# A change to a kernel

A Trainium2 kernel in raw Bass. Each change is traced through the code before it is run; then its result is given, and at the end why.

## The inputs

From the reference program:

~~~python
D_MODEL = 1024
BATCH = 1
SEQ = 256
DEPTH = 2
CTX_LEN = 256
GRID_W = 64
EPS = 1e-6
MLSTM_HEADS = 4
MLSTM_HEAD_DIM = D_MODEL // 8
MLSTM_WIDTH = MLSTM_HEADS * MLSTM_HEAD_DIM
MLSTM_CHUNK = 128
FORGET_BIAS = 4.0
SGU_GROUPS = 4
SGU_WIDTH = D_MODEL // 4
SGU_CHUNK = 128
CONV_WIDTH = D_MODEL // 4
CONV_K = 31
MIX_WIDTH = MLSTM_WIDTH + SGU_WIDTH + CONV_WIDTH
FFN_HIDDEN = int(math.ceil(8 * D_MODEL / 3 / 256)) * 256
Q_OFF = 0
K_OFF = MLSTM_WIDTH
V_OFF = 2 * MLSTM_WIDTH
O_OFF = 3 * MLSTM_WIDTH
GATE_OFF = 4 * MLSTM_WIDTH
SGU_OFF = GATE_OFF + 4 * MLSTM_HEADS
CONV_OFF = SGU_OFF + 2 * SGU_WIDTH
IN_COLS = CONV_OFF + 2 * CONV_WIDTH
HEAD_DIM = 64
N_HEADS = D_MODEL // HEAD_DIM
HEADS_A = N_HEADS // 2
HEADS_B = N_HEADS - HEADS_A
GQA_GROUP = 4
KV_A = HEADS_A // GQA_GROUP
KV_B = HEADS_B // GQA_GROUP
WINDOW = 128
Q_BLOCK = 128
HEADS_C = D_MODEL // (2 * HEAD_DIM)
FFN_HIDDEN_2 = ((8 * D_MODEL // 3 + 255) // 256) * 256
ROPE_THETA = 10000.0
NEG_INF = -1e30
def setup_inputs(seed=0):
    out = dict(first_inputs(seed))
    for name, value in second_inputs(seed + 1).items():
        if name != "x":
            out[name + "_2"] = value
    return out
def setup_inputs(seed=0):
    import zlib
    import numpy as np
    out = dict(_drawn_inputs(seed))
    spreads = {}
    factors = {'norm1_g': 5.265,
     'mlstm_g': 8.0,
     'sgu_ln_g': 8.0,
     'sgu_ln_b': 8.0,
     'sgu_b': 8.0,
     'conv_b': 8.0,
     'conv_ln_g': 8.0,
     'conv_ln_b': 8.0,
     'norm2_g': 6.511,
     'final_g': 2.76,
     'norm_mix_w_2': 8.0,
     'norm_ffn_w_2': 6.717,
     'ev_qn_a_2': 8.0,
     'ev_kn_a_2': 8.0,
     'ev_qn_b_2': 8.0,
     'ev_kn_b_2': 8.0,
     'ev_sink_a_2': 8.0,
     'od_qn_2': 8.0,
     'od_kn_2': 8.0,
     'od_lq1_2': 64.0,
     'od_lk1_2': 64.0,
     'od_lq2_2': 4.819,
     'od_lk2_2': 53.261,
     'od_subln_2': 64.0}
    for name, (base, spread) in spreads.items():
        noise = np.random.default_rng([zlib.crc32(name.encode()), seed]).standard_normal(out[name].shape)
        drawn = base * np.exp(spread * noise) if base else spread * noise
        out[name] = __import__('jax').numpy.asarray(drawn.astype(out[name].dtype))
    for name, factor in factors.items():
        out[name] = (out[name] * factor).astype(out[name].dtype)
    return out
~~~

## The kernel

This version passes the check below. Parts that the changes do not touch are left out, as marked.

~~~python
import math
import numpy as np
import concourse.bass as bass
from concourse import mybir
from concourse.alu_op_type import AluOpType as ALU
F32 = mybir.dt.float32
F32R = mybir.dt.float32r
ACT = mybir.ActivationFunctionType
AX = mybir.AxisListType
P = 128
D = 1024
KD = D // P
SEQ = 256
TOK = 2 * SEQ
TC = TOK // P
X, C = slice(0, SEQ), slice(SEQ, TOK)
EPS = 1e-6
GRID_W = 64
# ... lines 19 to 30 left out
B_MOD, N1, N2 = 0, 48, 56
B_QKVO, B_SC, M_G, SL_G, SL_B, C_B, CL_G, CL_B, B_GATE = 64, 80, 88, 92, 94, 96, 98, 100, 102
QN_A, KN_A, QN_B, KN_B, SUB, SINK = 64, 65, 66, 67, 68, 69
FINAL_G = 32
G_TAB, CW_TAB, L_TAB = 0, 1, (2, 3, 4, 5)
# ... lines 36 to 40 left out
GROUPS, PAIRS, LINKS = 4, 6, 6
ODD_TILES = tuple(8 * part + 2 * i + t for i in range(4) for part in (1, 0, 2) for t in range(2))
ODD_NORMED = tuple(e for e in range(24) if ODD_TILES[e] < 16)
STEPS = ((2, 3, 0, 1), (3, 2, 1, 0))
# ... lines 45 to 51 stand in the diff
        self.sem, self.begin, n = nc.alloc_semaphore(name), {}, 0
        for part, count in parts:
            self.begin[part] = n
            self.begin[part, "end"] = n = n + count
    def at(self, part, i):
        return self.sem, self.begin[part] + i + 1
    def end(self, part):
        return self.sem, self.begin[part, "end"]
# ... lines 60 to 63 left out
class Plan:
# ... lines 65 to 70 left out
    def items(self):
        A = self.A
        self.item, self.proj, self.outp, self.gu, self.down = [], {}, {}, {}, {}
        def add(*a):
            self.item.append(Item(*a))
            return len(self.item) - 1
        for L in range(4):
# ... lines 78 to 97 left out
    def schedule(self):
        self.mod_steps, self.mod_turn, self.mod_end = {}, {}, {}
# ... lines 100 to 102 left out
        for L, down0, down1 in ((0, range(0, 8, 2), range(6)), (2, (0, 4), ())):
            if L == 2:
                places += [(("mlstm", 1, e), self.proj[1][-1]) for e in range(1, 9)]
                places += [(("proj", 2, e), self.proj[2][e // 2]) for e in range(4, 12)]
            places += [(("hidden", L, f), self.gu[L, f // 2][1]) for f in range(12)]
            places += [(("down", L, 0, f), self.down[L, 0][f]) for f in down0]
            places += [(("hidden", L, f), self.gu[L, f // 2][1]) for f in range(12, 22)]
            places += [(("down", L, 1, f), self.down[L, 1][f]) for f in down1]
        assert len(places) == 4 * 3 * KD
        for s, (place, g) in enumerate(places):
            self.mod_steps.setdefault(place, []).append(s)
            if s + SIDES < len(places) and s + SIDES >= KD:
                before = g + 6 if g >= 0 else 2
                self.load_before.setdefault(before, []).append(s + SIDES)
            if s % KD == KD - 1:
                self.mod_end[place] = s // KD
        turns = [("proj", 0, 13), ("proj", 0, 23), ("hidden", 0, 8), ("down", 0, 0, 7), ("hidden", 0, 20), ("down", 0, 1, 6),
                 ("mlstm", 1, 9), ("out", 2, 0), ("hidden", 2, 8), ("hidden", 2, 14), ("down", 2, 1, 0)]
        for third, place in enumerate(turns):
            self.mod_turn[place] = third + 1
    def memory(self):
        nc = self.nc
        def sb(name, *shape):
            return nc.alloc_sbuf_tensor(name, list(shape), F32)
        self.ident, self.mean_d, self.mean_c = sb("ident", P, P), sb("mean_over_d", P, P), sb("mean_over_256", P, P)
# ... lines 128 to 130 left out
        self.eps = sb("eps", P, 1)
        self.zrow, self.orow = sb("zeros_row", 64, P), sb("ones_row", 64, P)
        self.xT = sb("xT", P, KD, TOK)
        self.ring = sb("weight_slots", P, SLOTS, SLOT)
        self.w_high = nc.alloc_sbuf_tensor("weights_high", [P, 2, SLOT], F32R)
        self.w_low = nc.alloc_sbuf_tensor("weights_low", [P, 2, SLOT], F32R)
        self.cols = sb("parameter_columns", P, 6, P)
        self.mods = sb("modulation", P, 4, 2, 48)
# ... lines 139 to 144 stand in the diff
        self.side = sb("modulation_slots", P, SIDES, THIRD)
        self.decay = sb("state_decay", P, 2, TC, HEADS)
        self.carried_m, self.minus_end_m = sb("carried_maximum", 64, 5), sb("minus_maximum_at_end", 64, 4)
        at = nc.alloc_sbuf_tensor_at
        room = nc.sbuf_base + (-nc.sbuf_base) % 64
        sb("rows_of_a_block", P, 4 * (2 * P + P) + 2 * KD * 16 + 16)
# ... lines 151 to 166 left out
        self.scr = at("scratch", [P, SCR], F32, offset=scr_at)
        self.h_high = at("input_high", [P, KD, TOK], F32R, offset=scr_at + 2048 * 4)
        self.h_low = at("input_low", [P, KD, TOK], F32R, offset=scr_at + (2048 + KD * TOK) * 4)
        self.bank = [nc.alloc_psum_tensor(f"bank{b}", [P, 512], F32) for b in range(8)]
# ... lines 171 to 220 left out
    def column(self, table, at, n=1):
        return self.cols[:, table, at:at + n]
    def even_key(self, a, kv, half):
        ps = slice(64 * half, 64 * half + 64)
# ... lines 225 to 232 stand in the diff
    def signals(self):
        nc = self.nc
        def S(name, *parts):
            return Signal(nc, name, parts)
        layers = range(4)
        self.vectors_in, self.columns_in = S("conditions_loaded", (0, 16)), S("columns_loaded", (0, 32))
        self.inputs_in = [nc.alloc_semaphore(f"input_{name}_loaded") for name in ("x", "ctx")]
        self.tables_in, self.context_in = S("tables_loaded", (0, 11 * 16)), S("next_context_loaded", (0, 16))
        self.slot_filled = [nc.alloc_semaphore(f"weight_slot_filled{s}") for s in range(SLOTS)]
        self.side_filled = [nc.alloc_semaphore(f"modulation_slot_filled{s}") for s in range(SIDES)]
# ... lines 243 to 254 stand in the diff
        self.first_squared = S("first_squares_made", *((p, KD) for p in halves))
        self.squared = S("squares_made", *((p, KD * kinds[p]) for p in order))
        self.square_joined, self.square_added = S("squares_joined", *((p, (KD - 2) * n) for p, n in kinds.items())), S(
            "squares_added", *kinds.items())
        self.final_var = S("final_variances", (0, 2))
        self.root = S("rstd_steps", *((p, 2) for p in [
            "first", ("out", 0), ("ffn", 0), ("out", 1), "context", ("ffn", 1), "final", ("out", 2), ("ffn", 2), ("out", 3)]))
        normed = [x for L in layers for x in (
            (("mix", L), 16), (("ffn", L), KD * (N_OUT[L] // SEQ)))]
        self.norm_t, self.norm_high, self.norm_low = S("inputs_scaled", *normed), S("inputs_high", *normed), S("inputs_low", *normed)
# ... lines 265 to 317 left out
def sync_program(m, sp):
    def step(s):
        third, k = divmod(s, KD)
# ... lines 321 to 326 stand in the diff
        it = m.item[g]
        if g >= SLOTS:
            sp.wait_ge(*m.low_made.at(0, 2 * (g - SLOTS) + 1))
        s = g % SLOTS
        sp.dma_start(m.ring[:, s, 0:it.k * it.c].rearrange("p (k c) -> p k c", k=it.k), it.src).then_inc(m.slot_filled[s], 16)
# ... lines 332 to 345 stand in the diff
def pool_program(m, pool):
    yT = m.yT
    def join_squares(place, t, squared, kinds=1):
        for k in range(1, KD - 1):
            for q in range(kinds):
                i, n = kinds * k + q, kinds * (k - 2) + q
                o = m.sq_sum[:, q, t]
                pool.wait_ge(*squared.at(place, i))
                if k > 1:
                    pool.wait_ge(*m.square_joined.at(place, n))
                pool.tensor_tensor(o, yT[:, 2 + q, t] if k == 1 else o, yT[:, 2 + i % 4, t], ALU.add).then_inc(m.square_joined.sem, 1)
    for half, t in enumerate((X, C)):
        join_squares(("first", half), t, m.first_squared)
    for L in range(4):
        n = slice(0, N_OUT[L])
        if L < 2:
            pool.wait_ge(*m.tile_done.at(0, m.item[m.proj[L][-1]].last_tile))
# ... lines 363 to 369 left out
def tensor_program(m, pe):
    bank, ident, xT, yT, big = m.bank, m.ident, m.xT, m.yT, m.big
    h_high, h_low = m.h_high, m.h_low
    def mm(o, w, r, start, stop, shared=False):
        return pe.matmul(o, w, r, start=start, stop=stop, skip_group_check=shared)
    def mm3(o, w, x, start, stop):
        mm(o, w[0], x[0], start, False)
        mm(o, w[0], x[1], False, False)
        return mm(o, w[1], x[0], False, stop)
    def turn(o, a):
        return pe.transpose(o, a, ident[0:a.shape[0], 0:a.shape[0]])
    def weights(g, half):
        pe.wait_ge(*m.low_made.at(0, 2 * g + half))
    def mod_step(s):
        third, k = divmod(s, KD)
        pe.wait_ge(m.side_filled[s % SIDES], 16 * (s // SIDES + 1))
# ... lines 386 to 402 stand in the diff
        for s in m.mod_steps.get(place, ()):
            mod_step(s)
    def add_squares(place, t, squared=m.squared, banks=(7,)):
        n = len(banks)
        pe.wait_ge(*m.square_joined.end(place))
        for q, b in enumerate(banks):
            mm(bank[b][:, t], m.mean_d[:, :], m.sq_sum[:, q, t], True, False)
        for q, b in enumerate(banks):
            i = n * (KD - 1) + q
            pe.wait_ge(*squared.at(place, i))
            mm(bank[b][:, t], m.mean_d[:, :], yT[:, 2 + i % 4, t], False, True).then_inc(m.square_added.sem, 1)
# ... lines 414 to 421 stand in the diff
                pe.wait_ge(*ready(k))
            hi, lo = m.parts(items[j])
            for t in range(2):
                c = slice(t * P, (t + 1) * P)
                i = mm3(bank[place(j, t)][:, 0:n[j]], (hi[:, k, c], lo[:, k, c]), (h_high[:, k, 0:n[j]], h_low[:, k, 0:n[j]]), k == 0,
                        k == KD - 1)
# ... lines 428 to 434 stand in the diff
        g, t = m.proj[L][e // 2], e % 2
        hi, lo = m.parts(g)
        c = slice(t * P, (t + 1) * P)
        pe.wait_ge(*m.projected.at(L, e - 4 if e in (4, 5) else e - banks))
        for k in range(KD):
            if t == 0 and k in (0, KD // 2):
                weights(g, k // (KD // 2))
            i = mm3(bank[e % banks][:, 0:n], (hi[:, k, c], lo[:, k, c]), (h_high[:, k, 0:n], h_low[:, k, 0:n]), k == 0, k == KD - 1)
        i.then_inc(m.tile_done.sem, 1)
        modulate("proj", L, e)
# ... lines 445 to 455 stand in the diff
        for e in range(16):
            projected_tile(L, 8 + e, TOK if 4 <= e < 12 else n)
            if e == 7:
                gate_columns(L)
            elif e == 8:
                decays(L)
            elif 9 <= e <= 10:
# ... lines 463 to 479 left out
    def layer_norm_sums(L, which, part, n):
# ... lines 481 to 492 left out
        else:
            for j in range(2):
                pe.wait_ge(*m.ln_s.at(L, 6 * which + j))
# ... lines 496 to 586 left out
    def mixer_out(L):
        n = N_OUT[L]
        per = n // SEQ
# ... lines 590 to 605 left out
    def hidden(L, pairs):
        n = N_OUT[L]
        per = n // SEQ
# ... lines 609 to 630 left out
    def down(L, part):
        n, nk, tile0 = N_OUT[L], (12, 10)[part], 12 * part
        per = n // SEQ
# ... lines 634 to 692 left out
        for half in range(2):
# ... lines 694 to 714 left out
        for half in range(2):
# ... lines 716 to 730 left out
    def even_product(s):
# ... lines 732 to 735 left out
        first, last = i in (0, 4), i in (3, 5)
# ... lines 737 to 739 left out
        for half in range(2):
            o = slice(64 * half, 64 * half + 64)
            mm(num[o, :], m.ev_v[:, a, c, 64 * kv:64 * kv + 64], m.PT[:, s % 3, half, :], first, last, shared=True)
        for half in range(2):
# ... lines 744 to 773 left out
                    pe.wait_ge(*m.rotated.at(L, 3 * (2 + (e - 7) // 3) + 2))
                even_scores(0, e - 7)
    def even_mixer(L):
# ... lines 777 to 783 stand in the diff
        n = GROUPS * LINKS
        for s in range(n + 1):
            g, i = divmod(s, LINKS)
# ... lines 787 to 803 left out
    def odd_head_sums(i):
# ... lines 805 to 808 left out
        mm(bank[5 + i % 2][:, 0:n], m.halves[:, :], m.od_sq[:, i % 2, 0:n], True, True).then_inc(m.head_sum.sem, 1)
    def odd_swap(i):
# ... lines 811 to 813 left out
        mm(bank[7][:, X], m.swap[:, :], big[:, ODD_TILES[ODD_NORMED[i]], X], True, True).then_inc(m.swapped.sem, 1)
# ... lines 815 to 856 left out
    def odd_sum(h):
# ... lines 858 to 860 left out
        mm(bank[5 + 2 * (h % 2)][:, :], m.mean_d[:, :], m.od_pre[h % 2], True, True).then_inc(m.odd_sum.sem, 1)
    def sub_mean(h):
# ... lines 863 to 866 left out
        mm(bank[2][q:q + 32, 0:SEQ], m.mean_d[:, 0:32], m.sub_sq[:, h % 2, :], True, True).then_inc(m.sub_mean.sem, 1)
# ... lines 868 to 904 left out
    def odd_mixer(L):
# ... lines 906 to 910 left out
        for s in range(20):
# ... lines 912 to 926 left out
                    pe.wait_ge(*m.odd_low.end(0))
                sub_mean((s - 5) // 2)
            if s in (13, 15):
# ... lines 930 to 943 stand in the diff
        mixer_out(L)
        feed_forward(L)
    even_mixer(2)
# ... lines 947 to 951 left out
def vector_program(m, dve):
    bank, xT, yT, big, cols, rs = m.bank, m.xT, m.yT, m.big, m.cols, m.rs
    tt, ts, stt, column = dve.tensor_tensor, dve.tensor_scalar, dve.scalar_tensor_tensor, m.column
    def muladd(o, a, s, b, op0=ALU.mult, op1=ALU.add):
        return stt(out=o, in0=a, scalar=s, in1=b, op0=op0, op1=op1)
# ... lines 957 to 963 left out
    def next_weights(g):
        if g + 1 < len(m.item):
            low_weights(g + 1)
    def coming_weights(L, e):
        if e in (0, 2):
            next_weights(m.proj[L][1 + e // 2])
        elif e >= 6 and e % 2 == 0:
# ... lines 971 to 986 stand in the diff
    def normed(which, L, n, place, second, also=None, halves=range(1, 2)):
        part, per = (("mix", "ffn")[which], L), n // SEQ
# ... lines 989 to 995 stand in the diff
            dve.wait_ge(*m.norm_high.at(part, i))
            muladd(m.h_low[:, k, t], m.t_[:, k % 2, t], m.mods[:, L, v, 24 * which + k:24 * which + k + 1],
                   m.h_high[:, k, t].bitcast(F32), ALU.add, ALU.subtract).then_inc(m.norm_low.sem, 1)
        for i in range(KD * per):
            k, v = i // per, i % per
# ... lines 1001 to 1006 stand in the diff
            if i == 2 * per - 1:
                low_weights(second, halves)
        for i in range((KD - 1) * per, KD * per):
            low(i)
    def rest_of_parameters():
        dve.wait_ge(*m.tables_in.end(0))
        dve.wait_ge(*m.columns_in.end(0))
# ... lines 1014 to 1017 left out
        for n in range(2):
# ... lines 1019 to 1022 left out
            dve.tensor_reduce(m.lams[:, n:n + 1], m.lamv[:, 4, :], AX.X, ALU.add).then_inc(m.params_v.sem, 1)
# ... lines 1024 to 1027 left out
    def gate_weights(L):
        dve.memset(m.gate_w, 0.0).then_inc(m.gate_w_set.sem, 1)
        dve.wait_ge(*m.gate_w_set.at(L, 0))
        dve.wait_ge(*m.tables_in.end(0))
# ... lines 1032 to 1038 left out
    def log_forget(L):
        dve.wait_ge(*m.gate_act.end(L))
        muladd(m.lf, m.lf, 0.0, m.r2[0:64, :], ALU.min, ALU.subtract).then_inc(m.gate_row.sem, 1)
        dve.memset(m.carried_m[:, 0:1], 0.0).then_inc(m.gate_row.sem, 1)
    def cumulated(L, chunks):
        if chunks[0] == 0:
            dve.wait_ge(*m.gate_row.at(L, 0))
        for c in chunks:
            for d in range(2):
                dve.tensor_tensor_scan(span(m.b_, c, d), m.orow[32 * d:32 * d + 32, :], span(m.lf, c, d), 0.0, ALU.mult,
                                       ALU.add).then_inc(m.gate_row.sem, 1)
    def maxima(L, steps):
# ... lines 1051 to 1054 left out
        for s in steps:
            if s:
                dve.wait_ge(*m.gate_row.at(L, 11 + 6 * s - 1))
            for d in range(2):
# ... lines 1059 to 1065 left out
                tt(m.carried_m[p_, s + 1:s + 2], m.M_[p_, end:end + 1], m.b_[p_, end:end + 1], ALU.add).then_inc(m.gate_row.sem, 1)
        if steps[-1] == 3:
            tt(m.r2[0:64, :], m.b_, m.M_, ALU.add).then_inc(m.gate_row.sem, 1)
# ... lines 1069 to 1075 left out
    def layer_norm(L, which, part, n):
        x = m.co if which else big[:, SV_T:SV_T + 2, :]
        gain = column(L_TAB[L], (SL_G, CL_G)[which], 2)
        if part == 0:
            dve.wait_ge(*m.ln_mean.at(L, which))
            for j in range(2):
                tt(x[:, j, 0:n], x[:, j, 0:n], bank[6][:, 0:n], ALU.subtract).then_inc(m.ln_v.sem, 1)
        else:
            dve.wait_ge(*m.ln_s.at(L, 6 * which + 3))
            for j in range(2):
                muladd(x[:, j, 0:n], x[:, j, 0:n], gain[:, j:j + 1], m.ln_r[:, 0:n], ALU.mult, ALU.mult).then_inc(m.ln_v.sem, 1)
    def spatial_gating(L, j, n):
# ... lines 1088 to 1090 left out
        tt(y_.rearrange("p (c q) -> p c q", c=nch), ps.rearrange("p (c q) -> p c q", c=nch),
           m.sgu_bb[:, L, j, :].unsqueeze(1).to_broadcast([P, nch, P]), ALU.add).then_inc(m.sgu_out.sem, 1)
        dve.wait_ge(*m.sgu_out.at(L, 2 * j))
        tt(y_, y_, big[:, U_T + j, 0:n], ALU.mult).then_inc(m.sgu_out.sem, 1)
    def conv_taps(L):
# ... lines 1096 to 1098 left out
        rows = SEQ // GRID_W
# ... lines 1100 to 1108 left out
        out, n, before = [], 2, [1] * len(chains_)
# ... lines 1110 to 1125 left out
        for o, i_, t, before, at in taps:
# ... lines 1127 to 1165 left out
    def mlstm(L):
# ... lines 1167 to 1201 left out
        def output_of(e, h, d):
# ... lines 1203 to 1224 left out
            else:
                tt(m.hb[:, 0:nch, :], num, rb, ALU.mult).then_inc(m.normal.sem, 1)
                dve.wait_ge(*m.normal.at(L, 3 * h + 1))
                tt(Hh, Hh, m.hb[:, 0:nch, :], ALU.add).then_inc(m.normal.sem, 1)
# ... lines 1229 to 1242 left out
        dve.tensor_reduce(m.post_ms[:, 0:N], m.post_sq[:, 0:N, :], AX.X, ALU.add).then_inc(m.post_v.sem, 1)
        dve.wait_ge(*m.post_s.end(L))
        tt(Hv, Hv, m.post_ms[:, 0:N].unsqueeze(2).to_broadcast([P, N, HD]), ALU.mult).then_inc(m.post_v.sem, 1)
        for j in range(HEADS):
            dve.wait_ge(*m.post_turned.at(L, j))
            muladd(yT[:, j, 0:n], bank[j][:, 0:n], column(L_TAB[L], M_G + j), big[:, O_T + j, 0:n], ALU.mult, ALU.mult).then_inc(m.y_made.sem, 1)
# ... lines 1249 to 1253 left out
    def add_gated(part, f, b, L, gate, n):
        for v in range(n // SEQ):
            t = slice(v * SEQ, (v + 1) * SEQ)
# ... lines 1257 to 1263 stand in the diff
                next_weights(g)
            dve.wait_ge(*m.tile_done.at(0, m.item[g].first_tile + e % 2))
            add_gated(("out", L), e, bank[e % 4], L, 16, n)
            modulate("out", L, e)
            if e == KD - 2 and L in (0, 2):
                gains(L, 1)
        low_weights(m.gu[L, 0][1], range(1))
    def hidden(L, pairs):
        n = N_OUT[L]
        for p in pairs:
# ... lines 1274 to 1277 left out
            for t in range(2):
# ... lines 1279 to 1281 left out
                dve.wait_ge(*m.tile_done.at(0, m.item[up].first_tile + t))
# ... lines 1283 to 1286 left out
    def down(L, part):
        for f in range(KD):
            g = m.down[L, part][f]
            next_weights(g)
            dve.wait_ge(*m.tile_done.at(0, m.item[g].last_tile))
            add_gated(("down", L, part), f, bank[f % 4], L, 40, N_OUT[L])
            modulate("down", L, part, f)
            if part and f == KD - 2 and L < 3:
                gains(L + 1, 0)
                if L == 1:
                    dve.wait_ge(*m.gains.at(2, 0))
                    tt(m.coef[:, 0, 0, :], m.coef[:, 0, 0, :], column(G_TAB, FINAL_G, KD), ALU.mult).then_inc(m.gains.sem, 1)
# ... lines 1299 to 1311 left out
    def even_scaled(i, L=2):
# ... lines 1313 to 1315 left out
        muladd(big[:, tile, :], big[:, tile, :], gain, m.ev_r[:, i % 3, :], ALU.mult, ALU.mult).then_inc(m.head_scaled.sem, 1)
    def even_rotated(i, L=2):
        xx, t1 = big[:, EVEN_TILES[EVEN_NORMED[i]], X], m.ev_t1[:, i % 2, :]
        dve.wait_ge(*m.swapped.at(L, i))
        tt(t1, bank[7][:, X], m.sin[:, :], ALU.mult).then_inc(m.rotated.sem, 1)
        tt(xx, xx, m.cos[:, :], ALU.mult).then_inc(m.rotated.sem, 1)
        dve.wait_ge(*m.rotated.at(L, 3 * i + 1))
        tt(xx, xx, t1, ALU.add).then_inc(m.rotated.sem, 1)
# ... lines 1324 to 1328 left out
        for half in range(2):
# ... lines 1330 to 1336 left out
    def even_shift(g):
# ... lines 1338 to 1341 left out
        if a == 0:
            sinks = m.nsinks[:, 4 * kv:4 * kv + 4].unsqueeze(1).to_broadcast([P, TC, 4])
            muladd(m.least, m.maxima, -1.0, sinks, ALU.mult, ALU.min).then_inc(m.even_shift.sem, 1)
# ... lines 1345 to 1347 left out
        dve.tensor_copy(m.shift.rearrange("p b (r j) -> p b r j", r=4)[:, :, :, 0:4],
                        m.least.unsqueeze(2).to_broadcast([P, TC, 4, 4])).then_inc(m.even_shift.sem, 1)
# ... lines 1350 to 1359 left out
    def even_cut(n, L=2):
# ... lines 1361 to 1384 left out
    def even_mixer(L):
# ... lines 1386 to 1393 left out
        for at in (0, 64):
            rows = slice(at, at + 36)
# ... lines 1396 to 1417 left out
    def odd_scaled(i, L=3):
# ... lines 1419 to 1423 left out
    def odd_rotated(i, L=3):
# ... lines 1425 to 1465 left out
    def odd_joined(h):
# ... lines 1467 to 1469 left out
        muladd(m.od_o[:, h, :], m.od_rec[:, C], m.lams[:, 5:6], m.od_rec[:, X]).then_inc(m.odd_join.sem, 1)
# ... lines 1471 to 1473 left out
    def sub_norm(b):
# ... lines 1475 to 1479 left out
        ts(ok, ps, 3.4028235e38 * 2.0 ** -80 / D, 2.0 ** -40, ALU.is_le, ALU.mult).then_inc(m.sub_v.sem, 1)
        ts(ms, ps, D / P, EPS * 2.0 ** -80, ALU.mult, ALU.add).then_inc(m.sub_v.sem, 1)
# ... lines 1482 to 1487 left out
    def odd_normalised(u, L=3):
# ... lines 1489 to 1493 left out
        for h in (2 * u, 2 * u + 1):
            dve.wait_ge(*m.y_high.at(L, h))
            tt(m.h_low[:, h, X], m.od_o[:, h, :], m.h_high[:, h, X].bitcast(F32), ALU.subtract).then_inc(m.y_low.sem, 1)
# ... lines 1497 to 1514 left out
    def odd_mixer(L):
        normed(0, L, TOK, ("ffn", 2), m.proj[L][1])
        dve.memset(m.od_shift, 0.0).then_inc(m.odd_set.sem, 1)
        ts(m.lams[:, 6:7], column(L_TAB[L], SUB), 1.0 - LAM_INIT, None, ALU.mult).then_inc(m.odd_set.sem, 1)
# ... lines 1519 to 1541 left out
    for t, value in ((m.mean_d, 1.0 / D), (m.mean_c, 1.0 / 256), (m.eps, EPS), (m.zrow, 0.0), (m.orow, 1.0), (m.cvec, 0.0),
                     (m.evac_scale, 1.0)):
        dve.memset(t[tuple([slice(None)] * len(t.shape))], value).then_inc(m.consts.sem, 1)
    dve.wait_ge(*m.consts.at(0, 6))
    dve.memset(m.evac_scale[:, K_T:K_T + 4], HD ** -0.5).then_inc(m.consts.sem, 1)
    for half, t in enumerate((X, C)):
        dve.wait_ge(m.inputs_in[half], 16)
        for k in range(KD):
            if k >= 4:
                dve.wait_ge(*m.square_joined.at(("first", half), max(0, k - 5)))
# ... lines 1552 to 1559 stand in the diff
        cut_y(L)
        mixer_out(L)
        feed_forward(L)
    even_mixer(2)
# ... lines 1564 to 1568 left out
def scalar_program(m, act):
    bank, xT, yT, big, cols, rs = m.bank, m.xT, m.yT, m.big, m.cols, m.rs
    F, column = act.activation, m.column
    def ln_exp_tables():
        act.preload_act_table_set("natural_log_exp_and_others")
    def high_weights(g, halves=range(2)):
# ... lines 1575 to 1577 left out
        if g >= 2:
            act.wait_ge(*m.tile_done.at(0, m.item[g - 2].last_tile))
        for q in halves:
            c = slice(q * w // 2, (q + 1) * w // 2)
            F(m.w_high[:, g % 2, c], m.ring[:, g % SLOTS, c], ACT.Copy).then_inc(m.high_made.sem, 1)
    def next_weights(g):
        if g + 1 < len(m.item):
            high_weights(g + 1)
    def condition(blk):
        for v in range(2):
            F(m.cvec[:, :, v], column(G_TAB, 16 * blk + 8 * v, KD), ACT.Silu).then_inc(m.conditions.sem, 1)
    def modulate(*place):
        if place not in m.mod_end:
# ... lines 1591 to 1597 stand in the diff
        if k >= 4:
            act.wait_ge(*m.square_joined.at(place, max(0, k - 5)))
        F(yT[:, 2 + k % 4, t], xT[:, k, t], ACT.Square).then_inc(m.squared.sem, 1)
    def two_squares(f):
        for q in range(2):
# ... lines 1603 to 1605 left out
            F(yT[:, 2 + i % 4, X], xT[:, f, X], ACT.Square, scale=column(G_TAB, FINAL_G + f) if q else 1.0).then_inc(m.squared.sem, 1)
    def final_roots():
        act.wait_ge(*m.final_var.end(0))
        F(rs[:, X], rs[:, X], ACT.Ln).then_inc(m.root.sem, 1)
        act.wait_ge(*m.root.at(("ffn", 1), 0))
        F(rs[:, X], rs[:, X], ACT.Exp, scale=-0.5).then_inc(m.root.sem, 1)
    def final_root():
        F(m.final_r, bank[7][:, X], ACT.Ln, bias=m.eps[:, :]).then_inc(m.root.sem, 1)
        act.wait_ge(*m.root.at("final", 0))
        F(m.final_r, m.final_r, ACT.Exp, scale=-0.5).then_inc(m.root.sem, 1)
    def rstd(place, t, b=7):
        if place != "first":
            act.wait_ge(*m.square_added.end(place))
        F(rs[:, t], bank[b][:, t], ACT.Ln, bias=m.eps[:, :]).then_inc(m.root.sem, 1)
        act.wait_ge(*m.root.at(place, 0))
        F(rs[:, t], rs[:, t], ACT.Exp, scale=-0.5).then_inc(m.root.sem, 1)
# ... lines 1622 to 1633 stand in the diff
            if i == per - 1:
                high_weights(second, halves)
    def gate_activations(L):
        ln_exp_tables()
        g_, a, bias = m.r1[0:64, :], m.r2[0:64, :], column(L_TAB[L], B_GATE)
        act.wait_ge(*m.gates_done.end(L))
        F(g_, bank[7][0:64, :], ACT.Identity, bias=bias[0:64, :]).then_inc(m.gate_act.sem, 1)
        F(m.lf, bank[7][64:P, :], ACT.Identity, bias=bias[64:P, :]).then_inc(m.gate_act.sem, 1)
# ... lines 1642 to 1644 left out
        F(a, a, ACT.Exp, scale=-1.0).then_inc(m.gate_act.sem, 1)
        act.wait_ge(*m.gate_act.at(L, 3))
        F(a, a, ACT.Ln, bias=m.orow[:, 0:1]).then_inc(m.gate_act.sem, 1)
    def row_exponents(L, steps):
# ... lines 1649 to 1651 left out
        for s in steps:
            for d in range(2):
                c = STEPS[d][s]
                p_, t, q_ = slice(32 * d, 32 * d + 32), slice(c * P, (c + 1) * P), slice(64 + 32 * d, 96 + 32 * d)
                F(m.r1[q_, t], m.M_[p_, t], ACT.Exp, scale=-1.0, bias=m.carried_m[p_, s:s + 1]).then_inc(m.row_exp.sem, 1)
                F(m.r2[q_, t], m.r1[p_, t], ACT.Exp, scale=1.0, bias=m.minus_end_m[p_, s:s + 1]).then_inc(m.row_exp.sem, 1)
# ... lines 1658 to 1661 left out
    def layer_norm(L, which, part, n):
# ... lines 1663 to 1665 left out
        if part == 0:
            for j in range(2):
                act.wait_ge(*m.ln_v.at(L, 4 * which + j))
                F(sq[:, j, 0:n], x[:, j, 0:n], ACT.Square).then_inc(m.ln_s.sem, 1)
        elif part == 1:
            ln_exp_tables()
            act.wait_ge(*m.ln_var.at(L, which))
            F(m.ln_r[:, 0:n], bank[7][:, 0:n], ACT.Ln, bias=m.eps[:, :]).then_inc(m.ln_s.sem, 1)
            act.wait_ge(*m.ln_s.at(L, base + 2))
            F(m.ln_r[:, 0:n], m.ln_r[:, 0:n], ACT.Exp, scale=-0.5).then_inc(m.ln_s.sem, 1)
        else:
            bias = column(L_TAB[L], (SL_B, CL_B)[which], 2)
            for j in range(2):
                act.wait_ge(*m.ln_v.at(L, 4 * which + 2 + j))
                o = yT[:, 6 + j, 0:n] if which else x[:, j, 0:n]
                F(o, x[:, j, 0:n], ACT.Silu if which else ACT.Identity, bias=bias[:, j:j + 1]).then_inc(m.ln_s.sem, 1)
    def sgu_tokens(L, j, n):
        nch = n // P
        act.wait_ge(*m.sgu_turned.at(L, j))
        F(m.sgu_tm[:, j, 0:nch, :], bank[6][:, 0:n].rearrange("p (c q) -> p c q", c=nch), ACT.Copy).then_inc(m.sgu_tokens.sem, 1)
    def projected_tile(L, e, f, o, n, banks=4, **k):
        act.wait_ge(*m.tile_done.at(0, m.item[m.proj[L][e // 2]].first_tile + e % 2))
        F(o, bank[e if e < 4 else e % banks][:, 0:n], f, **k).then_inc(m.projected.sem, 1)
    def mlstm_projection(L):
        n, tab = N_OUT[L], L_TAB[L]
        normed(0, L, TOK, m.proj[L][1], range(2) if L == 0 else range(1, 2))
        if L == 1:
            act.wait_ge(*m.norm_low.end(("mix", 1)))
            act.dma_start(xT[:, :, C], m.A["p_ctx_2"]).then_inc(m.context_in.sem, 16)
        for e in range(24):
            if e < 8:
# ... lines 1697 to 1704 left out
                elif e == 3:
                    act.wait_ge(*m.gate_w_set.at(L, 4))
                    F(m.gate_high[:, :, :], m.gate_w, ACT.Copy).then_inc(m.gate_w_high.sem, 1)
# ... lines 1708 to 1750 left out
        F(ms, ms, ACT.Ln, bias=m.eps[:, :], scale=1.0 / HD).then_inc(m.post_s.sem, 1)
        act.wait_ge(*m.post_s.at(L, 4))
        F(ms, ms, ACT.Exp, scale=-0.5).then_inc(m.post_s.sem, 1)
# ... lines 1754 to 1793 left out
    def down(L, part, after=None):
# ... lines 1795 to 1821 left out
    def even_root(i, L=2):
# ... lines 1823 to 1828 left out
        F(r, r, ACT.Exp, scale=-0.5).then_inc(m.head_root.sem, 1)
    def spread_keys(a, L=2):
        act.wait_ge(*m.rotated.at(L, 3 * a + 2))
        for half in range(2):
# ... lines 1833 to 1838 left out
        for half in range(2):
            F(m.PT[:, s % 3, half, :], bank[half][:, :], ACT.Exp, scale=SCALE).then_inc(m.even_exp.sem, 1)
    def even_shift_rows(g):
        act.wait_ge(*m.even_turned.at(0, g))
        F(m.shift_rows[:, g % 2, :], bank[2][:, :], ACT.Copy).then_inc(m.shift_high.sem, 1)
        if g < 2:
            F(m.sink_rows[0:4, g, :], bank[2][0:4, :], ACT.Exp, scale=SCALE,
              bias=column(L_TAB[2], SINK + g)[0:4]).then_inc(m.even_sink.sem, 1)
# ... lines 1847 to 1853 left out
        F(m.rec, m.rec, ACT.Exp, scale=-1.0).then_inc(m.even_rec.sem, 1)
    def even_cut(n, L=2):
# ... lines 1856 to 1891 left out
    def odd_root(i, L=3):
# ... lines 1893 to 1897 left out
        F(r, bank[5 + i % 2][:, 0:n], ACT.Ln, bias=m.eps[:, :]).then_inc(m.head_root.sem, 1)
        act.wait_ge(*m.head_root.at(L, 2 * i))
        F(r, r, ACT.Exp, scale=-0.5).then_inc(m.head_root.sem, 1)
    def odd_shift_rows(i):
        act.wait_ge(*m.odd_turned.at(0, i))
        F(m.odd_rows[:, i, :], bank[2][:, X], ACT.Copy).then_inc(m.odd_high.sem, 1)
# ... lines 1904 to 1926 left out
    def odd_reciprocal(h):
# ... lines 1928 to 1930 left out
        F(m.od_rec, bank[5 + 2 * (h % 2)][:, :], ACT.Ln, scale=float(D)).then_inc(m.odd_rec.sem, 1)
        act.wait_ge(*m.odd_rec.at(0, 2 * h))
        F(m.od_rec, m.od_rec, ACT.Exp, scale=-1.0).then_inc(m.odd_rec.sem, 1)
# ... lines 1934 to 1941 left out
    def odd_cut(u):
        for h in (2 * u, 2 * u + 1):
            act.wait_ge(*m.odd_y.at(0, h))
            F(m.h_high[:, h, X], m.od_o[:, h, :], ACT.Copy).then_inc(m.y_high.sem, 1)
# ... lines 1946 to 1966 left out
    act.dma_start(cols[:, 0, :], m.A["p_columns"][:, 0, :]).then_inc(m.vectors_in.sem, 16)
    act.dma_start(xT[:, :, X], m.A["p_x"]).then_inc(m.inputs_in[0], 16)
    act.wait_ge(*m.vectors_in.end(0))
    act.wait_ge(*m.consts.at(0, 5))
    condition(0)
    act.dma_start(xT[:, :, C], m.A["p_ctx"]).then_inc(m.inputs_in[1], 16)
    act.dma_start(m.ident[:, :], m.A["k_ident"]).then_inc(m.columns_in.sem, 16)
    act.dma_start(cols[:, 1:6, :], m.A["p_columns"][:, 1:6, :]).then_inc(m.columns_in.sem, 16)
    ln_exp_tables()
    act.wait_ge(*m.square_added.end(("first", 0)))
# ... lines 1977 to 1983 stand in the diff
        cut_y(L)
        mixer_out(L)
        feed_forward(L)
# ... lines 1987 to 2025 left out
def packed(inputs):
    i = inputs
    f = np.float32
    rows = np.zeros((6, P, P), f)
# ... lines 2030 to 2032 left out
    for at, a in ((0, i["c"]), (8, i["c_ctx"]), (16, i["c_2"]), (24, i["c_ctx_2"]), (FINAL_G, i["final_g"])):
# ... lines 2034 to 2037 left out
        for at, a in ((B_MOD, i["b_mod"]), (N1, i["norm1_g"]), (N2, i["norm2_g"]), (M_G, i["mlstm_g"]), (SL_G, i["sgu_ln_g"]),
                      (SL_B, i["sgu_ln_b"]), (C_B, i["conv_b"]), (CL_G, i["conv_ln_g"]), (CL_B, i["conv_ln_b"])):
# ... lines 2040 to 2045 left out
        for at, a in ((B_MOD, i["mod_b_2"]), (N1, i["norm_mix_w_2"]), (N2, i["norm_ffn_w_2"])):
            put(t, at, a[l])
    for t, at, a in ((4, QN_A, "ev_qn_a_2"), (4, KN_A, "ev_kn_a_2"), (4, QN_B, "ev_qn_b_2"), (4, KN_B, "ev_kn_b_2"),
                     (5, QN_A, "od_qn_2"), (5, KN_A, "od_kn_2")):
# ... lines 2050 to 2078 left out
~~~

## The check

Each version is built for the chip and then run in the instruction-level simulator with its race detector on. The run must end, and the outputs must be finite and agree with the reference within bounds. A version can fail by a data race, a semaphore race, a deadlock, NaN or inf, wrong values, a read of memory that it has not written, or a refusal by the build. The simulator fills memory that was never written with NaN and refuses most reads of bytes that still belong to an earlier tile. The race detector takes semaphore waits and drains, with what follows from them, as order. Queue order serves between TensorE's matmuls and transposes, except in the row-tile case below; on another engine it does not order a compute instruction's write after an earlier compute instruction's read, whatever the distance. It also counts as data races, when nothing orders them, two engines on one PSUM bank and 32-partition quadrant, reads included; two matmuls from different row tiles of one tiling mode into one bank and quadrant; and two Pool instructions in which different Q7 cores both read or both write the same 16 partitions, the cores being counted from each operand's start partition. A wait on an engine's compute instruction covers its earlier compute instructions. Most reads of SBUF or PSUM bytes last written under another tensor's name are refused, padding included.

## Change 1, to the kernel above

~~~diff
--- before.py
+++ after.py
@@ -45,7 +45,9 @@
 G_, W_, E_, KW_ = (0, 0), (0, 64), (1, 0), (1, 64)
 FIRST = tuple((j, k) for k in range(KD) for j, k in (((0, k), (1, k // 2)) if k % 2 == 0 else ((0, k),))) + tuple(
     (1, k) for k in range(KD // 2, KD))
+FIRST_LOADED = tuple((j, k) for k in range(KD - 2) for j in range(2)) + ((0, KD - 2), (0, KD - 1), (1, KD - 2), (1, KD - 1))
 THIRD = 2048
+PAIRS_OF_ROWS = KD // 2
 SIDES = 2
 class Signal:
     def __init__(self, nc, name, parts):
@@ -139,6 +141,7 @@
         self.coef = sb("norm_gains", P, 2, 2, KD)
         self.cvec = sb("condition_vectors", P, KD, 32)
         self.evac_scale = sb("projection_scales", P, 16)
+        self.summed = sb("sum_of_parts", P, 2)
         self.sinks, self.nsinks = sb("sinks", P, 8), sb("minus_sinks", P, 8)
         self.lams = sb("lambda", P, 8)
         self.rs = sb("rstd", P, TOK)
@@ -225,8 +228,10 @@
         return self.big[ps, (4, 10)[a], :] if half == kv else self.kd[ps, a, :]
     def mod_bank(self, third):
         return self.bank[(4, 5, 4, 5, 4, 5, 4, 4, 4, 5, 4, 5)[third]]
-    def mod_rows(self, third):
-        return self.scr[:, 0:TOK] if third == 0 else self.rs[:, :]
+    def pair_rows(self, i):
+        return self.scr[:, i % 2 * TOK:(i % 2 + 1) * TOK]
+    def third_at(self, third):
+        return third + PAIRS_OF_ROWS - 1
     def parts(self, g):
         it = self.item[g]
         return [w[:, g % 2, 0:it.k * it.c].rearrange("p (k c) -> p k c", k=it.k) for w in (self.w_high, self.w_low)]
@@ -243,12 +248,13 @@
         self.stored = nc.alloc_semaphore("stored")
         self.high_made, self.low_made = S("weight_halves_high", (0, 2 * len(self.item))), S("weight_halves_low", (0, 2 * len(self.item)))
         self.tile_done = S("weight_tile_multiplied", (0, self.item[-1].last_tile + 1))
-        self.consts, self.conditions = S("constants_set", (0, 8)), S("conditions_activated", (0, 4))
+        self.consts, self.conditions = S("constants_set", (0, 9)), S("conditions_activated", (0, 4))
         self.params_v, self.lam_exp = S("parameters_derived", (0, 9)), S("lambda_exponents", (0, 2))
-        self.stepped, self.mod_out, self.mod_turned = S("modulation_steps_multiplied", (0, 96)), S("modulation_rows_out", (0, 12)), S(
-            "modulation_turned", (0, 12))
-        self.biased, self.gains = S("modulation_thirds_biased", *((l, 3) for l in layers)), S(
-            "norm_gains_made", (0, 4), (1, 4), (2, 5), (3, 4))
+        n = 11 + PAIRS_OF_ROWS
+        self.stepped, self.mod_out, self.mod_turned = S("modulation_steps_multiplied", (0, 96)), S("modulation_rows_out", (0, n)), S(
+            "modulation_turned", (0, n))
+        self.biased, self.gains = S("modulation_biased", (0, n)), S(
+            "norm_gains_made", (0, 2 + 2 * PAIRS_OF_ROWS), (1, 4), (2, 5), (3, 4))
         halves = [("first", half) for half in range(2)]
         order = [("out", 0), ("ffn", 0), ("out", 1), "context", ("ffn", 1), ("out", 2), ("ffn", 2), ("out", 3)]
         kinds = {p: 2 if p == ("ffn", 1) else 1 for p in halves + order}
@@ -321,6 +327,11 @@
         w = (m.A["w_mod"], m.A["mod_w_2"])[third // 6][third // 3 % 2]
         if s >= SIDES:
             sp.wait_ge(*m.stepped.at(0, s - SIDES))
+        if third == 0:
+            at = D * (s % 2) + 256 * (s // 2)
+            sp.dma_start(m.side[:, s % SIDES, :].rearrange("p (k c) -> p k c", k=KD),
+                         w[:, at:at + 256].rearrange("(k p) c -> p k c", p=P)).then_inc(m.side_filled[s % SIDES], 16)
+            return
         at = THIRD * (third % 3)
         sp.dma_start(m.side[:, s % SIDES, :], w[k * P:(k + 1) * P, at:at + THIRD]).then_inc(m.side_filled[s % SIDES], 16)
     def weights(g):
@@ -332,14 +343,15 @@
     for s in range(SIDES):
         step(s)
     weights(0)
+    weights(1)
     for s in range(SIDES, KD):
         step(s)
-    weights(1)
+    weights(2)
     for dst, name in ((m.gate_raw, "p_gate_weights"), (m.lamv[:, 0:4, :], "p_lambda_vectors"), (m.sinks, "p_sinks"),
                       (m.sgu_wT, "p_sgu_wT"), (m.sgu_bb, "p_sgu_bias_rows"), (m.halves, "k_halves"), (m.swap, "k_swap"),
                       (m.cos, "k_cos"), (m.sin, "k_sin"), (m.blocked, "k_blocked"), (m.window, "k_window")):
         sp.dma_start(dst[tuple([slice(None)] * len(dst.shape))], m.A[name]).then_inc(m.tables_in.sem, 16)
-    for g in range(2, len(m.item)):
+    for g in range(3, len(m.item)):
         for s in m.load_before.get(g, ()):
             step(s)
         weights(g)
@@ -386,17 +398,33 @@
         if k == 0:
             pe.wait_ge(*m.conditions.at(0, 3 if third >= 6 else 1))
             if third >= 2:
-                pe.wait_ge(*m.biased.at(0, third - (1 if third in (7, 8) else 2)))
+                pe.wait_ge(*m.biased.at(0, m.third_at(third - (1 if third in (7, 8) else 2))))
         for j in range(4):
             i = mm(m.mod_bank(third)[32 * j:32 * j + 32, :], m.cvec[:, k, :], m.side[:, s % SIDES, 512 * j:512 * j + 512], k == 0, k == KD - 1)
         i.then_inc(m.stepped.sem, 1)
     def mod_turn(third):
         picked = ident[:, :].rearrange("p (j r) -> p j r", j=4)[:, :, 0:2]
-        rows = m.mod_rows(third)
-        pe.wait_ge(*m.mod_out.at(0, third))
+        pe.wait_ge(*m.mod_out.at(0, m.third_at(third)))
         for c in range(4):
-            i = mm(m.mod_bank(third)[:, 8 * c:8 * c + 8].rearrange("p (j v) -> p j v", j=4), rows[:, c * P:(c + 1) * P], picked, True, True)
+            i = mm(m.mod_bank(third)[:, 8 * c:8 * c + 8].rearrange("p (j v) -> p j v", j=4), m.rs[:, c * P:(c + 1) * P], picked, True, True)
         i.then_inc(m.mod_turned.sem, 1)
+    def first_piece(s):
+        i, what = divmod(s, 2)
+        pe.wait_ge(m.side_filled[s % SIDES], 16 * (s // SIDES + 1))
+        if s == 0:
+            pe.wait_ge(*m.conditions.at(0, 1))
+        elif what == 0 and i >= 2:
+            pe.wait_ge(*m.biased.at(0, i - 2))
+        for k in range(KD):
+            j = k % 4
+            o = mm(bank[4 + i % 2][32 * j:32 * j + 32, 256 * what:256 * what + 256], m.cvec[:, k, :],
+                   m.side[:, s % SIDES, 256 * k:256 * k + 256], k < 4, k >= 4)
+        o.then_inc(m.stepped.sem, 1)
+    def first_turn(i):
+        pe.wait_ge(*m.mod_out.at(0, i))
+        for c in range(4):
+            o = mm(bank[4 + i % 2][:, 2 * c:2 * c + 2], m.pair_rows(i)[:, c * P:(c + 1) * P], m.summed[:, :], True, True)
+        o.then_inc(m.mod_turned.sem, 1)
     def modulate(*place):
         if place in m.mod_turn:
             mod_turn(m.mod_turn[place])
@@ -414,8 +442,15 @@
     def keep_busy(b, n):
         for _ in range(n):
             mm(bank[b][:, 0:P], m.mean_d[:, :], ident[:, :], True, True)
-    def first_tiles(items, n, place, ready):
-        for j, k in FIRST:
+    def loading(k):
+        if k < KD - 2:
+            first_piece(k + 2)
+            if k % 2:
+                first_turn(k // 2 + 1)
+    def first_tiles(items, n, place, ready, first=False):
+        for j, k in FIRST_LOADED if first else FIRST:
+            if first and j == 0:
+                loading(k)
             if k in (0, KD // 2):
                 weights(items[j], k // (KD // 2))
             if j == 0:
@@ -428,7 +463,7 @@
                 if k == KD - 1:
                     i.then_inc(m.tile_done.sem, 1)
     def first_projected(L, n):
-        first_tiles(m.proj[L][0:2], n, lambda j, t: 2 * j + t, lambda k: m.norm_low.at(("mix", L), 2 * k + 1))
+        first_tiles(m.proj[L][0:2], n, lambda j, t: 2 * j + t, lambda k: m.norm_low.at(("mix", L), 2 * k + 1), L == 0)
         for e in range(4):
             modulate("proj", L, e)
     def projected_tile(L, e, n, banks=4):
@@ -445,11 +480,11 @@
     def mlstm_projection(L):
         n = N_OUT[L]
         first_projected(L, (n, n))
-        if L == 0:
-            pe.wait_ge(*m.tables_in.end(0))
         for e in range(4, 8):
             projected_tile(L, e, n)
         pe.wait_ge(*m.gate_w_set.end(L))
+        if L == 0:
+            pe.wait_ge(*m.tables_in.end(0))
         for k in range(KD):
             i = mm3(bank[7][:, :], (m.gate_high[:, k, :], m.gate_low[:, k, :]), (h_high[:, k, :], h_low[:, k, :]), k == 0, k == KD - 1)
         i.then_inc(m.gates_done.sem, 1)
@@ -777,7 +812,7 @@
         even_projection(L)
         pe.wait_ge(*m.projected.end(L))
         pe.wait_ge(*m.even_set.end(0))
-        pe.wait_ge(*m.mod_out.at(0, 8))
+        pe.wait_ge(*m.mod_out.at(0, m.third_at(8)))
         even_turn(0)
         pe.wait_ge(*m.keys_spread.end(L))
         pe.wait_ge(*m.rotated.end(L))
@@ -930,14 +965,14 @@
                 sub_spread((s - 13) // 2)
         for u in (2, 3):
             sub_spread(u)
+    pe.wait_ge(*m.consts.at(0, 7))
+    for s in range(SIDES):
+        first_piece(s)
+    for half, t in enumerate((X, C)):
+        add_squares(("first", half), t, m.first_squared)
+    pe.wait_ge(*m.columns_in.end(0))
     pe.wait_ge(*m.consts.end(0))
-    for k in range(KD):
-        mod_step(k)
-        if k in (4, 6):
-            add_squares(("first", k // 2 - 2), (X, C)[k // 2 - 2], m.first_squared)
-    pe.wait_ge(*m.columns_in.end(0))
-    mod_turn(0)
-    keep_busy(6, 8)
+    first_turn(0)
     for L in range(2):
         mlstm_projection(L)
         mlstm(L)
@@ -971,16 +1006,26 @@
             next_weights(m.proj[L][e // 2])
     def bias(third):
         l4, at = third // 3, 16 * (third % 3)
-        dve.wait_ge(*m.mod_turned.at(0, third))
+        dve.wait_ge(*m.mod_turned.at(0, m.third_at(third)))
         o = m.mods[:, l4, :, at:at + 16].rearrange("p v (j c) -> p c j v", j=4)
         b = cols[:, L_TAB[l4], B_MOD + at:B_MOD + at + 16].rearrange("p (j c) -> p c j", j=4).unsqueeze(3).to_broadcast([P, 4, 4, 2])
         tt(o, m.mod_bank(third)[:, 0:32].rearrange("p (c j v) -> p c j v", c=4, j=4), b, ALU.add).then_inc(m.biased.sem, 1)
     def modulate(*place):
         if place in m.mod_turn:
             bias(m.mod_turn[place])
+    def first_pair(i):
+        r = slice(2 * i, 2 * i + 2)
+        dve.wait_ge(*m.mod_turned.at(0, i))
+        o = m.mods[:, 0, :, 0:16].rearrange("p v (s k) -> p s k v", s=2)[:, :, r, :]
+        b = cols[:, L_TAB[0], B_MOD:B_MOD + 16].rearrange("p (s k) -> p s k", s=2)[:, :, r].unsqueeze(3).to_broadcast([P, 2, 2, 2])
+        tt(o, bank[4 + i % 2][:, 0:8].rearrange("p (s k v) -> p s k v", s=2, k=2), b, ALU.add).then_inc(m.biased.sem, 1)
+        dve.wait_ge(*m.biased.at(0, i))
+        for v in range(2):
+            muladd(m.coef[:, 0, v, r], m.mods[:, 0, v, 8 + 2 * i:10 + 2 * i], 1.0, column(L_TAB[0], N1 + 2 * i, 2), ALU.add,
+                   ALU.mult).then_inc(m.gains.sem, 1)
     def gains(l4, which):
         at, s = ((N1, 8), (N2, 32))[which]
-        dve.wait_ge(*m.biased.at(l4, 2 * which))
+        dve.wait_ge(*m.biased.at(0, m.third_at(3 * l4 + 2 * which)))
         for v in range(2):
             muladd(m.coef[:, which, v, :], m.mods[:, l4, v, s:s + KD], 1.0, column(L_TAB[l4], at, KD), ALU.add,
                    ALU.mult).then_inc(m.gains.sem, 1)
@@ -989,7 +1034,8 @@
         dve.wait_ge(*m.root.at(place, 1))
         if also:
             dve.wait_ge(*m.root.at(also, 1))
-        dve.wait_ge(*m.gains.at(L, 2 * which + (2 if L == 2 else 1)))
+        if L or which:
+            dve.wait_ge(*m.gains.at(L, 2 * which + (2 if L == 2 else 1) if L else 2 * PAIRS_OF_ROWS + 1))
         def low(i):
             k, v = i // per, i % per
             t = slice(v * SEQ, (v + 1) * SEQ)
@@ -1001,6 +1047,9 @@
             t = slice(v * SEQ, (v + 1) * SEQ)
             if k >= 2:
                 dve.wait_ge(*m.norm_low.at(part, i - 2 * per))
+            if L == 0 and which == 0 and i % (2 * per) == 0:
+                first_pair(k // 2)
+                dve.wait_ge(*m.gains.at(0, k + 1))
             muladd(m.t_[:, k % 2, t], xT[:, k, t], m.coef[:, which, v, k:k + 1], rs[:, t], ALU.mult, ALU.mult).then_inc(m.norm_t.sem, 1)
             if i >= per:
                 low(i - per)
@@ -1257,7 +1306,7 @@
             muladd(xT[:, f, t], b[:, t], m.mods[:, L, v, gate + f:gate + f + 1], xT[:, f, t]).then_inc(m.added.sem, 1)
     def mixer_out(L):
         n = N_OUT[L]
-        dve.wait_ge(*m.biased.at(L, 1))
+        dve.wait_ge(*m.biased.at(0, m.third_at(3 * L + 1)))
         for e in range(KD):
             g = m.outp[L][e // 2]
             if e % 2 == 0:
@@ -1552,8 +1601,7 @@
             tt(yT[:, 2 + k % 4, t], xT[:, k, t], xT[:, k, t], ALU.mult).then_inc(m.first_squared.sem, 1)
     low_weights(0)
     dve.wait_ge(*m.columns_in.end(0))
-    bias(0)
-    gains(0, 0)
+    dve.tensor_reduce(m.summed[:, :], m.ident[:, :].rearrange("p (j r) -> p r j", j=4)[:, 0:2, :], AX.X, ALU.add).then_inc(m.consts.sem, 1)
     for L in range(2):
         mlstm_projection(L)
         mlstm(L)
@@ -1591,7 +1639,7 @@
             return
         third = m.mod_end[place]
         act.wait_ge(*m.stepped.at(0, KD * third + KD - 1))
-        F(m.mod_rows(third), m.mod_bank(third)[:, :], ACT.Copy).then_inc(m.mod_out.sem, 1)
+        F(rs[:, :], m.mod_bank(third)[:, :], ACT.Copy).then_inc(m.mod_out.sem, 1)
         if third == 5:
             condition(1)
     def square(place, k, t):
@@ -1622,12 +1670,20 @@
     def coming_weights(L, e):
         if e % 2 and e + 1 < N_TILES[L]:
             next_weights(m.proj[L][(e + 1) // 2])
+    def pair_out(i):
+        act.wait_ge(*m.stepped.at(0, 2 * i + 1))
+        if i >= 2:
+            act.wait_ge(*m.mod_turned.at(0, i - 2))
+        F(m.pair_rows(i), bank[4 + i % 2][:, :], ACT.Copy).then_inc(m.mod_out.sem, 1)
     def normed(which, L, n, second, halves=range(1, 2)):
         part, per = (("mix", "ffn")[which], L), n // SEQ
-        act.wait_ge(*m.biased.at(L, 2 * which))
+        if L or which:
+            act.wait_ge(*m.biased.at(0, m.third_at(3 * L + 2 * which)))
         for i in range(KD * per):
             k, v = i // per, i % per
             t = slice(v * SEQ, (v + 1) * SEQ)
+            if L == 0 and which == 0 and i % (2 * per) == 0:
+                pair_out(k // 2)
             act.wait_ge(*m.norm_t.at(part, i))
             F(m.h_high[:, k, t], m.t_[:, k % 2, t], ACT.Identity,
               bias=m.mods[:, L, v, 24 * which + k:24 * which + k + 1]).then_inc(m.norm_high.sem, 1)
@@ -1977,7 +2033,6 @@
     act.wait_ge(*m.square_added.end(("first", 1)))
     rstd("first", slice(0, TOK))
     high_weights(0)
-    modulate("start", KD - 1)
     for L in range(2):
         mlstm_projection(L)
         mlstm(L)
~~~

### Trace

1. Hunks in order.
   - Constants: `FIRST_LOADED` and `PAIRS_OF_ROWS = 4`.
   - Memory: `summed`, [P, 2].
   - Helpers: `pair_rows(i)` is scratch columns 0:512 or 512:1024, and `third_at(third)` = third + 3.
   - Signals: `consts` 9, `mod_out`/`mod_turned`/`biased` 15 each, layer-0 `gains` 10.
   - SP `step`: third 0 is loaded as column pieces of 256.
   - SP order: `weights(1)` before steps 2..7, `weights(2)` after them, main loop from 3.
   - PE: `mod_step` waits shifted, `mod_turn` on `rs`, new `first_piece`, `first_turn`, `loading`, `first_tiles` with a flag, tables wait moved, new start.
   - DVE: `bias` index, `first_pair`, `gains` index, `normed`, `mixer_out`, and a `tensor_reduce` into `summed`.
   - ACT: `pair_out`, `normed`, and `modulate("start", 7)` removed.

2. Pieces and values. Piece s has i = s//2, what = s%2, and loads columns 1024·what + 256·i for all eight k. This fills 8·256 = 2048 = THIRD columns of a side slot. In `first_piece`, j = k%4, with start at k = 0..3 and stop at k = 4..7, so each 32-partition quadrant gets one opener and one accumulation. Does piece what=1 spoil what=0 through the bit clearing over the bank? The Trainium skill (PSUM) says `first_mm` clears bits, not data, over the bank and the quadrants written. Columns 0:256 are complete by then, so their data stays.

3. The turn. `summed[p, r]` sums `ident[p, 32j+r]` over j, which is 1 at p = 32j+r for r = 0, 1. So `pair_rows` chunk c transposed times `summed` adds the four partial rows. Output column is 2c+v with c = 2·what + kk, and `first_pair` reads `(s k v)` with s = what. The destination is `p v (s k) -> p s k v` at k = 2i, 2i+1. Shift goes to columns 0..7 and scale to 8..15, as `bias` lays them. Values agree.

4. `summed` is written by the DVE reduce after `columns_in.end`. `consts`: seven memsets, the `evac_scale` memset (8), the reduce (9). PE waits `consts.at(0, 7)` = 8 first and `consts.end` = 9 before `first_turn(0)`. The bytes exist before the read.

5. Start-up cycle? PE runs pieces 0, 1, the square sums, turn 0. ACT does `rstd`, `high_weights(0)`, then `pair_out(0)`, which needs stepped 2. DVE `low_weights(0)` needs ACT's high half, which needs only the square sums and SP's `weights(0)` load. Turn 0 then frees `first_pair(0)`. No cycle.

6. First trips of `first_tiles`. At k=0 PE issues piece 2 and waits `norm_low` index 1, made at DVE i=3. Then (1,0) needs item 1's low half, also made at i=3. At k=1 it issues piece 3 and turn 1. Turn 1 needs `pair_out(1)`, which ACT reaches at i=4 after `norm_t` 3, and DVE i=4 waits for turn 1. PE waits only for things before i=4, so this moves.

7. Middle and last. k=3: piece 5, turn 2 needs `pair_out(2)` at ACT i=8 (stepped 6, `mod_turned` 1). DVE reaches i=7 from pair 1. k=5: piece 7, and turn 3 needs ACT i=12, reached from pair 2. Pieces 4 and 6 wait `biased` index 0 and 1, so bank 4 or 5 is free of the DVE read. `pair_out(2)` waits turn 0 before overwriting its scratch half. No race appears here.

8. `gains`: pair k//2 makes two increments, and the wait `at(0, k+1)` is 2, 4, 6, 8. The ffn wait is index 9, value 10, and the declared count is 2+8 = 10. `biased` totals 4 + 11 = 15 = n. `mods` bias reads on ACT follow `norm_t`, which follows the DVE wait on `biased`. These close.

9. `stepped` stays at 96, one increment per piece. `side_filled[0]` receives steps 0, 2, 4, 6, that is 64, before the tables. The next use of slot 0 is step 8, with the PE wait `16 * (s // SIDES + 1)` = 80. Who loads step 8?

10. `schedule` is not altered: `if s + SIDES < len(places) and s + SIDES >= KD`, `before = g + 6 if g >= 0 else 2`, `self.load_before.setdefault(before, []).append(s + SIDES)`. Step 8 is registered by place s=6 and step 9 by s=7. The removed ACT call `modulate("start", KD - 1)` shows that third 0 ends at the start place. The line giving those places their g is left out. The `else 2` branch serves a negative g. Every printed place takes g from `proj`, `gu` or `down`, and the start places precede every item, so they are the natural users. Then `load_before[2]` = [8, 9].

11. The old loop `for g in range(2, len(m.item))` visited g=2 and issued `step(8)`, `step(9)` before `weights(2)`. The new one is `for g in range(3, len(m.item))`. The explicit `weights(2)` replaces only the weight load. The explicit steps are `range(SIDES)` and `range(SIDES, KD)`, so 0..7. Nothing issues steps 8 and 9.

12. Consequence. PE in layer 0's projection reaches `mod_step(8)` and waits `side_filled[0]` >= 80 with the semaphore at 64. Could step 10 supply the missing 16? SP `step(10)` first waits `stepped.at(0, 8)` = 9, and PE has made 8 increments. SP waits for PE and PE waits for SP. SP then stops all later weight loads. No other queue increments `side_filled`, so the wait never ends.

13. Remaining places. `weights(2)` depends on `SLOTS`, whose value is left out; the printed `g + 6` does not settle it. The PE tables wait still precedes the gate matmuls. `mod_bank(1)` is bank 5, and `mod_step(8)` comes after PE waited `norm_low` index 15, past `first_pair(3)`'s read. The reduce on DVE has fp32 operands in SBUF. Other tenants of scratch columns 0:1024 are left out.

14. Weighing. The piecewise arithmetic and the PE/ACT/DVE handshake hold. The fault met first is the lost `load_before[2]`: side loads 8 and 9 are never issued, PE stalls at the first step of third 1, and SP stalls at step 10. This holds on every schedule, given that the start places carry a negative g, the only use visible for the `else 2`. The forecast is a deadlock.

Verdict before the run: it deadlocks (chance of passing: 5 in 100).

### Result

The version deadlocked.

~~~text
DeadlockException: Deadlock detected!
simulate(): machine quiescent with 18 timeline(s) still parked — deadlock:
  core 0 I-102: parked on SemWait { wait: SyncWait { sync_type: semaphore, id: 120, ant_name: Some("modulation_steps_multiplied"), wait_mode: sem_ge_imm, wait_value: Some(9), wait_reg: None }, receive_overhead_ns: 0 }
  core 0 I-1112: parked on SemWait { wait: SyncWait { sync_type: semaphore, id: 110, ant_name: Some("modulation_slot_filled0"), wait_mode: sem_ge_imm, wait_value: Some(80), wait_reg: None }, receive_overhead_ns: 12 }
  core 0 I-13226: parked on SemWait { wait: SyncWait { sync_type: semaphore, id: 113, ant_name: Some("weight_halves_high"), wait_mode: sem_ge_imm, wait_value: Some(9), wait_reg: None }, receive_overhead_ns: 7 }
[cut]
~~~

## Trying a fix

Steps 10 to 12 found it: wait value 80 on `modulation_slot_filled0` is PE at `mod_step(8)`, 9 on `modulation_steps_multiplied` is SP at `step(10)`. The printed `weight_halves_high` wait likely follows; the message is cut. The key 2 in `schedule` must become 3, keeping the new load order.

~~~diff
--- before.py
+++ after.py
@@ -115,5 +115,5 @@
             self.mod_steps.setdefault(place, []).append(s)
             if s + SIDES < len(places) and s + SIDES >= KD:
-                before = g + 6 if g >= 0 else 2
+                before = g + 6 if g >= 0 else 3
                 self.load_before.setdefault(before, []).append(s + SIDES)
             if s % KD == KD - 1:
~~~

SP now issues steps 8 and 9 before `weights(3)`. They wait for 7 and 8 increments of `stepped`, from pieces 6 and 7, which need only weight items 0 and 1, so no new cycle appears. Slot 0 then reaches 80 before step 10. Keys from `g + 6` start at 8 and stay served. The risk is a race hidden behind the stall, chiefly over scratch columns 512:1024, whose other tenants are left out. Chance of passing: 81 in 100.

The patched version passed the check.

The patch cures the fault: the parked waits are met and the check passes, though the patched version was not run on a chip. It keeps every part of the change. The pass also confirms the negative g, on which the cause rested through left-out entries. "The key 2 in `schedule` must become 3" says too much: issuing `load_before[2]` in `sync_program` before the loop would also serve. No other place needs mending.

## Why change 1 failed

A semaphore wait whose increments are never issued cannot pass; the rule follows from the code and the message. Before the change, the loop began at 2, the key under which `schedule` filed both loads, so `for s in m.load_before.get(g, ())` issued them. The Trainium skill's page on debugging hangs names unsatisfiable semaphore waits as a cause, so a chip would hang too (not run).

The trace in hindsight. The forecast was right and reached the real cause. Steps 10 to 12 decided it, and they hold. Step 10 rested on the left-out start entries, inferring a negative g from the `else 2` branch; the one-line repair settles that. The doubts of step 13 about `SLOTS` and the other tenants of scratch columns 0:1024 are closed for the check by the patched version, which passed. The handshake of steps 5 to 8 also stands unchanged in that version. The trace named no second fault, and none appeared.

To carry over. When a change hoists an iteration out of a loop and raises the loop's start, list everything else that the loop body did for that index, and check that no entry below the new start, in a table keyed by it, is left without code that serves it.
